# A change to a kernel

A Trainium2 kernel in raw Bass. Each change is traced through the code before it is run; then its result is given, and at the end why.

## The inputs

From the reference program:

~~~python
D_MODEL = 2048
BATCH = 1
SEQ = 256
DEPTH = 1
DN_HEADS = 16
DN_DK = 128
DN_DV = 128
DN_CONV = 4
DN_CHUNK = 64
DN_QK = DN_HEADS * DN_DK
DN_V = DN_HEADS * DN_DV
DA_HEADS = 16
DA_HEAD_DIM = 64
DA_V_DIM = 2 * DA_HEAD_DIM
DA_QK = DA_HEADS * 2 * DA_HEAD_DIM
DA_V = DA_HEADS * DA_V_DIM
Q_BLOCK = 128
D_FF = -(-8 * D_MODEL // (3 * 256)) * 256
DEEPNORM_ALPHA = (2 * DEPTH) ** 0.25
DEEPNORM_BETA = (8 * DEPTH) ** -0.25
LN_EPS = 1e-5
RMS_EPS = 1e-6
IN_SIZES = (DN_QK, DN_QK, DN_V, DN_V, DN_HEADS, DN_HEADS, DA_QK, DA_QK, DA_V, D_MODEL, D_MODEL)
D_IN = sum(IN_SIZES)
kernel_name = 'hybrid_gdn_diffattn_alibi_deepnorm'
_drawn_inputs = setup_inputs
def setup_inputs(seed: int = 0) -> dict:
    key = jax.random.key(seed)
    ks = jax.random.split(key, 16)
    f32 = jnp.float32
    bounds = _partition_bounds()
    def dense(k, shape, fan_in, gain=1.0):
        return jax.random.normal(k, shape, f32) * (gain * fan_in ** -0.5)
    col_scale = np.ones((D_IN,), np.float32)
    col_scale[bounds[2]:bounds[3]] = DEEPNORM_BETA
    col_scale[bounds[8]:bounds[9]] = DEEPNORM_BETA
    x = jax.random.normal(ks[0], (BATCH, SEQ, D_MODEL), f32)
    w_in = dense(ks[1], (DEPTH, D_MODEL, D_IN), D_MODEL) * jnp.asarray(col_scale)
    conv_w = dense(ks[2], (DEPTH, DN_CONV, 2 * DN_QK + DN_V), DN_CONV)
    a_log = jnp.log(jax.random.uniform(ks[3], (DEPTH, DN_HEADS), f32, 1.0, 16.0))
    dt = jnp.exp(jax.random.uniform(ks[4], (DEPTH, DN_HEADS), f32, math.log(1e-3), math.log(1e-1)))
    dt_bias = dt + jnp.log(-jnp.expm1(-dt))
    dn_norm_w = 1.0 + 0.02 * jax.random.normal(ks[5], (DEPTH, DN_DV), f32)
    da_lambda = 0.1 * jax.random.normal(ks[6], (DEPTH, 4, DA_HEAD_DIM), f32)
    da_norm_w = 1.0 + 0.02 * jax.random.normal(ks[7], (DEPTH, DA_V_DIM), f32)
    w_branch_a = dense(ks[8], (DEPTH, DN_V, D_MODEL), DN_V, DEEPNORM_BETA)
    w_branch_b = dense(ks[9], (DEPTH, DA_V, D_MODEL), DA_V, DEEPNORM_BETA)
    w_out = dense(ks[10], (DEPTH, D_MODEL, D_MODEL), D_MODEL, DEEPNORM_BETA)
    ln_g = 1.0 + 0.02 * jax.random.normal(ks[11], (DEPTH, 2, D_MODEL), f32)
    ln_b = 0.02 * jax.random.normal(ks[12], (DEPTH, 2, D_MODEL), f32)
    w_gate = dense(ks[13], (DEPTH, D_MODEL, D_FF), D_MODEL, DEEPNORM_BETA)
    w_up = dense(ks[14], (DEPTH, D_MODEL, D_FF), D_MODEL, DEEPNORM_BETA)
    w_down = dense(ks[15], (DEPTH, D_FF, D_MODEL), D_FF, DEEPNORM_BETA)
    return {'x': x, 'w_in': w_in, 'conv_w': conv_w, 'a_log': a_log, 'dt_bias': dt_bias,
            'dn_norm_w': dn_norm_w, 'da_lambda': da_lambda, 'da_norm_w': da_norm_w,
            'w_branch_a': w_branch_a, 'w_branch_b': w_branch_b, 'w_out': w_out,
            'ln_g': ln_g, 'ln_b': ln_b, 'w_gate': w_gate, 'w_up': w_up, 'w_down': w_down}
def setup_inputs(seed=0):
    import zlib
    import numpy as np
    out = dict(_drawn_inputs(seed))
    spreads = {}
    factors = {'a_log': 3.048, 'dn_norm_w': 8.0, 'da_lambda': 3.354, 'da_norm_w': 8.0}
    for name, (base, spread) in spreads.items():
        noise = np.random.default_rng([zlib.crc32(name.encode()), seed]).standard_normal(out[name].shape)
        drawn = base * np.exp(spread * noise) if base else spread * noise
        out[name] = __import__('jax').numpy.asarray(drawn.astype(out[name].dtype))
    for name, factor in factors.items():
        out[name] = (out[name] * factor).astype(out[name].dtype)
    return out
~~~

## The kernel

This version passes the check below. Parts that the changes do not touch are left out, as marked.

~~~python
import math
from contextlib import ExitStack
import numpy as np
import concourse.bass as bass
from concourse import mybir
F32 = mybir.dt.float32
I32 = mybir.dt.int32
F32R = mybir.dt.float32r
ALU = mybir.AluOpType
ACT = mybir.ActivationFunctionType
X = mybir.AxisListType.X
P = 128
D = 2048
SEQ = 256
TOK = SEQ // P
KC = D // P
HEADS = 16
HB = 4
NB = HEADS // HB
CH = 64
SB = 32
CONV = 4
D_FF = -(-8 * D // (3 * 256)) * 256
NG = 512
TK = 2
CONV_SLOTS = [(8, 10), (16, 18), (24, 26)]
DA_TURN = [{19: 5, 20: 2, 21: 5, 22: 4}, {25: 3, 26: 4, 28: 4, 29: 3, 30: 2}]
DA_TURN_FIRST = [{s: 2 for s in range(8, 16)}, {s: 2 for s in range(16, 24)}]
HEAD_SLOTS = [0, 6, 12, 18]
PV_SLOTS = [5, 11, 17, 23]
OH_SLOTS = [9, 15, 21, 27]
OT2_SLOTS = [11, 17, 23, 29]
CONV_LINKS, BUILD_LINKS, SCAN_LINKS, DA_LINKS = 12, 14, 7, 25
OT_SLOTS = (12, 14)
TURN = range(1, 7)
TURN_HI = 8
GAIN = (11, 13)
XP = [(0, 2), (2, 4), (4, 8), (8, 12), (12, 16)]
HALVED = 2
ROWS = range(2, 6)
WARM = 2
LATE_LO = 4
ROUNDS = 5
TPG = KC // TK
RING = 4
AHEAD = 3
ALPHA = 2.0 ** 0.25
LAMBDA_INIT = 0.8 - 0.6 * math.exp(0.0)
LN_EPS = 1e-5
RMS_EPS = 1e-6
FG = D_FF // NG
PIECES = [(0, 4), (4, 8), (8, FG)]
BODY = 4 * TPG
N_DN, N_DA = 0, NB * BODY
N_GB = N_DA + NB * BODY
N_BR = N_GB + BODY
N_OUT = N_BR + 2 * BODY
N_FFN = N_OUT + BODY
N_TILES = N_FFN + 2 * TPG * FG + 4 * (D_FF // P // TK)
LEVELS = 6
CONST = {}
# ... lines 62 to 66 left out
NCONST = _at
PARAM = {}
# ... lines 69 to 72 left out
NPARAM = _at
SC = {"beta": (0, 8), "eg": (8, 16), "tail": (16, 24), "g": (24, 32), "glo": (32, 40)}
NSC = 40
NCUR = 24
DS = {"e": (0, 8), "rinv": (8, 16), "rk": (16, 24), "ss": (24, 32), "qs": (32, 40), "os": (40, 48), "rs": (48, 56)}
NDS = 56
def build(nc, xT, xrow, weights, w_ab, consts, early, params, lam_in, ln_in, out):
    ctx = ExitStack()
    def sb(name, shape, dt=F32):
        return ctx.enter_context(nc.sbuf_tensor(name, shape, dt))
    def sem(name):
        return ctx.enter_context(nc.semaphore(name))
    with ctx:
# ... lines 86 to 88 left out
        def tmp(name, shape):
            return dn.enter_context(nc.sbuf_tensor(name, shape, F32))
        cT = tmp("cT", [P, 3, HB, SEQ])
        decm = tmp("decm", [P, 8, P])
        AT = tmp("AT", [P, 8, P])
        QKT = tmp("QKT", [P, 8, P])
        TTf = tmp("TTf", [P, 8, P])
        T = tmp("T", [P, 8, CH])
# ... lines 97 to 105 left out
        S = tmp("S", [P, HB, P])
        zs = tmp("zs", [P, 2, NG])
        g_hi, g_lo = (dn.enter_context(nc.sbuf_tensor(n, [P, 8, P], F32R)) for n in ("g_hi", "g_lo"))
        g_r = dn.enter_context(nc.sbuf_tensor("g_r", [P, TOK * HEADS], F32R))
# ... lines 110 to 123 left out
        sm = sb("sm", [P, 72])
        after_r = sb("after_r", [P, P], F32R)
        dsm = sb("dsm", [P, NDS])
        half = sb("half", [P, 8])
# ... lines 128 to 131 left out
        lnmv = sb("lnmv", [P, TOK, 2])
# ... lines 133 to 144 left out
        pg = [[ctx.enter_context(nc.psum_tensor(f"pg{a}{t}", [P, NG], F32)) for t in range(TOK)] for a in range(2)]
        B = [ctx.enter_context(nc.psum_tensor(f"B{i}", [P, NG], F32)) for i in range(4)]
        def c(name):
            a, b = CONST[name]
            return cst[:, a:b]
        def s_(name):
            a, b = SC[name]
            return cur[:, a:b]
# ... lines 153 to 155 left out
        C8 = [b[:, 0:8 * SB].rearrange("p (h d) -> p h d", h=8) for b in B]
        def conv_bank(kind, half):
            return B[1 if kind == 0 and half else 0]
        def bc(ap, n):
            return ap.unsqueeze(2).broadcast_to([P, ap.shape[1], n])
        def rep(ap, m):
            return ap.unsqueeze(1).broadcast_to([P, m, ap.shape[1]])
        def d_(name):
            a, b = DS[name]
            return dsm[:, a:b]
        def by_body(ap):
            return ap.rearrange("p (j h) -> p j h", h=HB)
        def flat(ap):
            return ap.rearrange("p a b -> p (a b)")
        def units(buf):
            return buf[:, :, :, :].rearrange("p t h d -> p (t h) d")
# ... lines 172 to 176 left out
        def xt(a, b):
            return xt4[a // 4][:, a % 4:a % 4 + b - a, :]
# ... lines 179 to 181 left out
        def ring(r):
            return whi[:, r], wlo[:, r]
        def stay(i):
            return [flat(act_b[:, f, 4 * i:4 * i + 4, :]).rearrange("p (k n) -> p k n", k=TK) for f in range(2)]
        def out_at(q):
            return stay(q) if q < RING else ring(q - RING)
        def ffn_at(f):
            return ring(f % RING) if f < RING or f >= TPG else stay(f - RING)
        LAST = 2 * (FG - 8)
        def end_at(s):
            return stay(s - 3 * LAST) if 3 * LAST <= s < 3 * LAST + 2 else ring(s % RING)
# ... lines 193 to 198 left out
        half_full = [sem(f"half_full{i}") for i in range(HALVED)]
        ab_full = sem("ab_full")
        first_hi = sem("first_hi")
        first_lo = sem("first_lo")
        zeros = sem("zeros")
        const_full = sem("const_full")
        ln_full = sem("ln_full")
        lnT_full = sem("lnT_full")
        xres_full = [sem("xres_full0"), sem("xres_full1")]
        xres_used = sem("xres_used")
        out_full = sem("out_full")
        x_hi = sem("x_hi")
        x_lo = sem("x_lo")
        once = """pe_passed pe_ab pe_abT act_ab2 dve_ab2 act_abT dve_two pe_sc0 act_pro dve_pro dve_sc0 act_tot dve_lam act_lam
            dve_lnT dve_x1 pe_x1T act_x1f act_x1T dve_x1T pe_y act_beta act_var dve_var act_root act_sig act_xn pro_chain ln_chain""".split()
        counted = """pe_conv dve_conv act_silu dve_cw act_tap
            dve_g rows pe_dt act_decay pe_ktok act_sqk dve_ktail pe_kk dve_at dve_t act_tt pe_p dve_p pe_t
            pe_p21 act_p21 pe_x21 act_x21 pe_v dve_v pe_kq dve_qk
            pe_z dve_vn pe_so act_s act_o0 pe_ks dve_r pe_o1 dve_o1 pe_qtok act_osq act_sqq
            dve_oh pe_oT act_oT dve_oT
            dve_qkT pe_s dve_s1 dve_mx act_exp dve_pd pe_pT act_pT pe_pv act_oss dve_oh2 pe_oT2
            act_oT2 dve_oT2 dve_m pe_mT dve_turn act_mT dve_mT dve_qs pool_rs dve_ss pool_rinv dve_os pool_os pool_chain conv_chain build_chain scan_chain da_chain gain_chain""".split()
        N = {n: sem(n) for n in once + counted}
        class Chain:
            def __init__(self, eng, sm_, base=0):
                self.eng, self.sem, self.base, self.n = eng, sm_, base, 0
            def mark(self, ins):
                self.n += 1
                ins.then_inc(self.sem, 1)
                return self.base + self.n
            def until(self, count):
                self.eng.wait_ge(self.sem, count)
            def __call__(self, ins):
                self.until(self.mark(ins))
        def hi(buf, k, n, t0=0, t1=SEQ):
            return buf[:, 0, bass.ds(k, n), t0:t1]
        def lo(buf, k, n, t0=0, t1=SEQ):
            return buf[:, 1, bass.ds(k, n), t0:t1]
        def ffn_walk(eng, up, down):
            n, g, cnt = N_FFN, 4 * NB + 2 + NB + 2, NB
            up(n, g, cnt, None)
            with eng.Fori(1, 4) as f:
                up(n + 2 * TPG * f, g + f, cnt + f, (act_x, 4 * (f - 1)), f - 1)
# ... lines 242 to 258 left out
        def _(sp):
            def x_in(i):
                a, b = XP[i]
                sp.dma_start(xt(a, b), xT[a // 4, :, a % 4:a % 4 + b - a, :]).then_inc(xt_full[i], 16)
            def w_in(i):
                if i < HALVED:
                    sp.dma_start(raw[:, i, 0], weights[i][:, 0:NG]).then_inc(half_full[i], 16)
                    sp.dma_start(raw[:, i, 1], weights[i][:, NG:2 * NG]).then_inc(raw_full[i], 16)
                else:
                    sp.dma_start(raw[:, i].rearrange("p k n -> p (k n)"), weights[i]).then_inc(raw_full[i], 16)
            for i in range(4):
                x_in(i)
                w_in(i)
            x_in(4)
            sp.dma_start(w_first, w_ab.rearrange("p (k c) -> p k c", c=2 * HEADS)).then_inc(ab_full, 16)
            total = weights.shape[0]
            def later(m, rs=range(RING)):
                for r in rs:
                    sp.wait_ge(hi_done, RING * m + r - RING + 1)
                    sp.wait_ge(lo_done, RING * m + r - RING + 1)
                    sp.dma_start(raw[:, r].rearrange("p k n -> p (k n)"),
                                 weights[bass.ds(RING * m + r, 1)].rearrange("o p n -> (o p) n")
                                 ).then_inc(raw_full[r], 16)
            out_m = N_OUT // RING
            later(1, range(0, 2))
            sp.dma_start(cst[:, :], consts).then_inc(const_full, 16)
            sp.dma_start(par[:, :], params).then_inc(const_full, 16)
            sp.dma_start(vda[:, 0, 0:4 * CH], lam_in).then_inc(const_full, 16)
            later(1, range(2, RING))
            with sp.Fori(2, out_m) as m:
                later(m)
            sp.wait_ge(N["dve_oT2"], 1 + HEADS)
            sp.dma_start(ln_rows, ln_in[0, 0, :, :].rearrange("a (c p) -> (a c) p", p=P)).then_inc(lnT_full, 16)
            for g in range(2):
                sp.dma_start(xres[g], xrow[g]).then_inc(xres_full[g], 16)
            for i in range(6):
                later(out_m + i)
                if i == 1:
                    sp.wait_ge(N["dve_m"], 1 + NB)
                if 1 <= i < 5:
                    a = slice((i - 1) * NG, i * NG)
                    sp.dma_start(lnp[:, :, a], ln_in[0, :, :, a]).then_inc(ln_full, 16)
                if i in (3, 5):
                    g = (i + 1) // 2
                    sp.wait_ge(xres_used, g - 1)
                    sp.dma_start(xres[g % 2], xrow[g]).then_inc(xres_full[g % 2], 16)
            at = out_m + 6
            with sp.Fori(at, total // RING) as m:
                later(m)
            sp.wait_ge(N["dve_x1"], 8)
            sp.dma_start(lnp, ln_in[1]).then_inc(ln_full, 16)
            for i in range(8):
                t, cq = divmod(i, 4)
                sp.wait_ge(N["dve_x1"], 8 + i + 1)
                sp.dma_start(out[0, t * P:(t + 1) * P, cq * NG:(cq + 1) * NG], y[:, t, cq * NG:(cq + 1) * NG]
                             ).then_inc(out_full, 16)
            sp.wait_ge(out_full, 16 * 8)
        @block.tensor
        def _(pe):
            def mm(o, l, r, start=True, stop=True):
                return nc.tensor.matmul(o, l, r, start=start, stop=stop)
# ... lines 320 to 350 left out
            def half_tile(m, at, x, k0, pair, t, first, last):
                pe.wait_ge(hi_done, m + 1)
                pe.wait_ge(lo_done, m + 1)
                for k in range(TK):
                    xh = x[:, 0, k0 + k, t * P:(t + 1) * P]
                    xl = x[:, 1, k0 + k, t * P:(t + 1) * P]
                    mm(pg[pair][t][:, :], xh, at[0][:, k, :], first and k == 0, False)
                    mm(pg[pair][t][:, :], xh, at[1][:, k, :], False, False)
                    end = mm(pg[pair][t][:, :], xl, at[0][:, k, :], False, last and k == TK - 1)
                return end
# ... lines 361 to 387 left out
            def x_ready(s):
                need = {4: 4, 6: 5}
                if s in need:
                    pe.wait_ge(x_hi, need[s])
                    pe.wait_ge(x_lo, need[s])
            def turn_conv(j, kind, half):
                pe.wait_ge(evac[[0, 1, 0][kind]], 2 * j + [1, 1, 2][kind])
                pe.wait_ge(N["dve_conv"], 1 + 6 * j + 2 * kind + (0 if kind == 0 else half))
                if kind == half == 0 and not isinstance(j, int):
                    pe.wait_ge(N["act_sqq"], 1 + j)
# ... lines 398 to 407 left out
            def dn_conv(j, s):
                for kind, slots in enumerate(CONV_SLOTS):
                    for half in range(2):
                        if s == (slots[0] if kind == 0 else slots[half]):
                            turn_conv(j, kind, half)
            def waits_end():
                pe.sem_inc(N["pe_passed"], 1)
            def sub(q):
                return slice(q * SB, (q + 1) * SB)
# ... lines 417 to 543 left out
            def da_mix(j, s):
# ... lines 545 to 553 left out
                for h, s0 in enumerate(HEAD_SLOTS):
# ... lines 555 to 564 left out
                    if s == s0 + 4:
                        pe.wait_ge(N["dve_pd"], 1 + HB * j + h + 1)
                        pe.wait_ge(N["dve_oT2"], 1 + HB * j + max(h - 1, 0))
                        pe.wait_ge(N["dve_oT"], 1 + 2 * NB)
                        for i in range(3):
                            last = nc.tensor.transpose(B[0][:, i * P:(i + 1) * P], pr[:, 0, i * P:(i + 1) * P], ident)
                        last.then_inc(N["pe_pT"], 1)
                for h in range(HB):
                    if s == OT2_SLOTS[h]:
                        pe.wait_ge(N["dve_oh2"], 1 + HB * j + h + 1)
                        pe.wait_ge(N["dve_oT2"], 1 + HB * j + h)
                        pe.wait_ge(N["act_pT"], 1 + HB * j + min(h + 2, HB))
                        pe.wait_ge(N["dve_oT"], 1 + 2 * NB)
# ... lines 578 to 580 left out
            def turn_rows(cnt, n):
                pe.wait_ge(N["dve_m"], 1 + cnt + 1)
                pe.wait_ge(N["dve_mT"], 1 + cnt)
                for t in range(TOK):
                    for i in range(4):
                        last = nc.tensor.transpose(B4[t][:, i, :], hraw[:, t, i * P:(i + 1) * P], ident)
                last.then_inc(N["pe_mT"], 1)
            def body(n, g, a, mixes=(), before=None):
                for i in range(4):
                    pair = i % 2
                    pe.wait_ge(evac[pair], g + i // 2)
                    for q in range(TPG):
                        s = i * TPG + q
                        if before:
                            before(s)
                        gemm_tile(n + s, s, a, TK * q, pair, q == TPG - 1)
                        for mix in mixes:
                            mix(s)
# ... lines 599 to 622 left out
            def pair_of_groups(n, g, regs, x1=False):
                if x1:
                    first_up(n, g)
                for i in range(1 if x1 else 0, 2):
                    pe.wait_ge(evac[i], g)
                    for q in range(TPG):
                        gemm_tile(n + i * TPG + q, q, regs[i], TK * q, i, q == TPG - 1)
            pe.wait_ge(N["dve_oT2"], 1 + HEADS)
            g0 = 4 * NB + 2
            pair_of_groups(N_BR, g0, (act_a, act_b))
            with pe.Fori(1, NB) as j:
                pair_of_groups(N_BR + 2 * TPG * j, g0 + j, (act_a, act_b))
            def merged_ready(s):
                if s in (0, TPG - 2):
                    pe.wait_ge(N["dve_mT"], 1 + NB - (s == 0))
            def turn_x1(t, cq):
                i = 4 * t + cq
                pe.wait_ge(N["act_xn"], i + 1)
                if i >= 4:
                    pe.wait_ge(N["act_x1f"], i - 3)
                for q in range(4):
                    last = nc.tensor.transpose(B4[i % 4][:, q, :],
                                               y[:, t, (4 * cq + q) * P:(4 * cq + q + 1) * P], ident)
                last.then_inc(N["pe_x1T"], 1)
# ... lines 647 to 665 left out
            def up(n, g, cnt, place, cq=None):
                pair_of_groups(n, g, (act_a, act_a), isinstance(n, int) and n == N_FFN)
            def down(piece, n, g, tiles, buf, cnt, place):
                pe.wait_ge(N["dve_mT"], 1 + cnt - 1)
                for i in range(4):
                    pe.wait_ge(evac[i % 2], g + i // 2)
# ... lines 672 to 681 left out
                    for q in range(tiles):
                        if piece == 2 and i == 0 and q == tiles - 2:
                            pe.wait_ge(N["dve_mT"], 1 + cnt)
                        gemm_tile(n + tiles * i + q, tiles * i + q, buf, TK * q, i % 2, q == tiles - 1)
                        if piece == 2 and i == 0 and q == 1:
# ... lines 687 to 689 left out
        def _(act):
            def copy(o, i, scale=1.0):
                return nc.scalar.activation(o, i, ACT.Copy, scale=scale)
            def split(n, s):
                if isinstance(n, int) and n + s + AHEAD >= N_TILES:
                    return
                rounds, r = divmod(s + AHEAD, RING)
                act.wait_ge(raw_full[r], (16 // RING) * n + 16 * (rounds + 1))
                act.wait_ge(tile_used, n + s)
                copy(whi[:, r], raw[:, r]).then_inc(hi_done, 1)
            def split_to(m, used, at):
                act.wait_ge(raw_full[m % RING], 16 * (m // RING + 1))
                act.wait_ge(tile_used, used)
                copy(at[0], raw[:, m % RING]).then_inc(hi_done, 1)
            def x_in(i):
                a, b = XP[i]
                act.wait_ge(xt_full[i], 16)
                copy(act_x[:, 0, a:b, :], xt(a, b)).then_inc(x_hi, 1)
            def w_in(i):
                if i < HALVED:
                    act.wait_ge(half_full[i], 16)
                    copy(whi[:, i, 0], raw[:, i, 0]).then_inc(first_hi, 1)
                    act.wait_ge(raw_full[i], 16)
                    copy(whi[:, i, 1], raw[:, i, 1]).then_inc(hi_done, 1)
                else:
                    act.wait_ge(raw_full[i], 16)
                    copy(whi[:, i], raw[:, i]).then_inc(hi_done, 1)
# ... lines 717 to 751 left out
            def rows_out(pair, dst, func=ACT.Copy, scale=1.0):
                for t in range(TOK):
                    last = nc.scalar.activation(dst(t), pg[pair][t][:, :], func, scale=scale)
                last.then_inc(evac[pair], 1)
            def dn_evac(n, i, j):
                act.wait_ge(tile_used, n)
                if i < 3:
                    act.wait_ge(N["pe_conv"], 1 + 6 * j + 2 * i)
                    rows_out(i % 2, lambda t: hraw[:, t, :])
                else:
                    act.wait_ge(N["dve_oh"], 1 + 2 * j)
                    rows_out(1, lambda t: zs[:, t, :], ACT.Silu)
            def dn_conv(j, s):
                for kind, slots in enumerate(CONV_SLOTS):
                    if s in slots:
                        half = slots.index(s)
                        act.wait_ge(N["pe_conv"], 1 + 6 * j + 2 * kind + half + 1)
                        if half == 0:
                            act.wait_ge(N[("pe_ks", "pe_v", "pe_qtok")[kind]], 1 + (1, 2, 1)[kind] * j)
# ... lines 771 to 839 left out
            def body(n, evac_fn, mixes=()):
                for s in range(BODY):
                    split(n, s)
                    for mix in mixes:
                        mix(s)
                    if s % TPG == TPG - 1:
                        evac_fn(n + s + 1, s // TPG)
# ... lines 847 to 866 left out
            def da_mix(j, s):
# ... lines 868 to 876 left out
                for h, s0 in enumerate(HEAD_SLOTS):
# ... lines 878 to 887 left out
                    if s == OT2_SLOTS[h]:
                        act.wait_ge(N["pe_oT2"], 1 + HB * j + h + 1)
                        copy(hi(act_b, HB * j + h, 1), B[0][:, 0:SEQ].unsqueeze(1)).then_inc(N["act_oT2"], 1)
            body(N_DA, lambda n, i: da_evac(n, i, 0, True),
                 [lambda s: dn_scan(NB - 1, s, True)])
# ... lines 893 to 895 left out
            def gb_evac(n, i):
                act.wait_ge(tile_used, n)
                rows_out(i % 2, lambda t: gates[:, 1, t, NG * i:NG * i + NG], ACT.Copy if i < 2 else ACT.Sigmoid)
            def gates_late(s):
                if 24 <= s < 30:
                    a, i = divmod(s - 24, 4)
                    if s == 24:
                        act.wait_ge(evac[0], 4 * NB + 2)
                        act.wait_ge(evac[1], 4 * NB + 1)
                    g = gates[:, a, :, NG * i:NG * i + NG]
                    nc.scalar.activation(g, g, ACT.Sigmoid).then_inc(N["act_sig"], 1)
            body(N_GB, gb_evac, [lambda s: da_mix(NB - 1, s), gates_late])
            def turn_rows(n, place):
                buf, k = place
                act.wait_ge(N["pe_mT"], 1 + n + 1)
                for t in range(TOK):
                    copy(hi(buf, k, 4, t * P, (t + 1) * P), B4[t]).then_inc(N["act_mT"], 1)
            def split_turned(n, place):
                act.wait_ge(N["dve_turn"], 1 + n + 1)
                copy(hi(*place, 4), turned).then_inc(N["act_mT"], 2)
            def pair_of_groups(n, after):
                for s in range(2 * TPG):
                    split(n, s)
                    if s == TURN_HI and after:
                        after()
            pair_of_groups(N_BR, None)
            with act.Fori(1, NB) as j:
                pair_of_groups(N_BR + 2 * TPG * j, lambda: split_turned(j - 1, (act_x, 4 * (j - 1))))
            def normalize(i, t, cq):
                act.wait_ge(N["act_var"], TOK * i + t + 1)
                yv = y[:, t, cq * NG:(cq + 1) * NG]
                nc.scalar.activation(yv, yv, ACT.Identity, bias=sm[:, 60 + t:61 + t], scale=sm[:, 58 + t:59 + t]
                                     ).then_inc(N["act_xn"], 1)
            def gain_x1(t, cq):
                i = 4 * t + cq
                act.wait_ge(N["pe_x1T"], i + 1)
                if i == 0:
                    act.wait_ge(N["dve_lnT"], 1)
                if i >= 4:
                    act.wait_ge(N["dve_x1T"], i - 3)
                for q in range(4):
                    k = 4 * cq + q
                    last = nc.scalar.activation(xf[i % 4][:, q, :], B4[i % 4][:, q, :], ACT.Identity,
                                                bias=lnT[:, KC + k:KC + k + 1], scale=lnT[:, k:k + 1])
                last.then_inc(N["act_x1f"], 1)
            def round_x1(t, cq):
                i = 4 * t + cq
                act.wait_ge(N["act_x1f"], i + 1)
                copy(act_a[:, 0, 4 * cq:4 * cq + 4, t * P:(t + 1) * P], xf[i % 4]).then_inc(N["act_x1T"], 1)
            def split_ffn(f):
                split_to(N_FFN + f, N_FFN + f - TPG + 1, ffn_at(f))
            for s in range(2 * TPG + 5):
                split(N_OUT, s)
                if s == 1:
                    turn_rows(0, (act_x, 4 * (NB - 1)))
            for q in range(TPG):
                split_to(N_OUT + 3 * TPG + q, N_OUT + min(2 * TPG + 5 + q, 3 * TPG), out_at(q))
            split_ffn(0)
            split_ffn(1)
            normalize(0, 0, 0)
            normalize(0, 0, 1)
            split_ffn(2)
            normalize(0, 0, 2)
            normalize(0, 0, 3)
            gain_x1(0, 0)
            round_x1(0, 0)
            split_ffn(3)
            for cq in range(1, 4):
                gain_x1(0, cq)
                split_ffn(cq + 3)
                round_x1(0, cq)
            normalize(0, 1, 0)
            normalize(0, 1, 1)
            split_ffn(7)
            gain_x1(1, 0)
            normalize(0, 1, 2)
            round_x1(1, 0)
            gain_x1(1, 1)
            normalize(0, 1, 3)
            round_x1(1, 1)
            for cq in range(2, 4):
                gain_x1(1, cq)
                round_x1(1, cq)
            for f in range(8, 12):
                split_ffn(f)
            def up(n, g, cnt, place, cq=None):
                first = isinstance(n, int) and n == N_FFN
                for s in range(TPG - 1 if first else 0, 2 * TPG):
                    if not first or s > TPG:
                        split(n, s)
                    if s == TURN_HI and place:
                        split_turned(cnt - 2, place)
                    if s == TPG - 1:
                        act.wait_ge(tile_used, n + TPG)
                        act.wait_ge(N["dve_m"], 1 + cnt)
                        if first:
                            act.wait_ge(N["dve_x1T"], 8)
                        for t in range(TOK):
                            last = nc.scalar.activation(vda[:, t, :], pg[0][t][:, :], ACT.Silu)
                        last.then_inc(evac[0], 1)
            def down(piece, n, g, tiles, buf, cnt, place):
                for s in range(4 * tiles):
                    if piece < 2:
                        split(n, s)
                    elif s + AHEAD < 4 * tiles:
                        split_to(n + s + AHEAD, n + min(s, 3 * tiles), end_at(s + AHEAD))
                    if piece < 2 and s == TURN_HI:
                        split_turned(cnt - 2, place)
                    if piece == 2 and s == 1:
                        turn_rows(1, place)
                    if piece == 2 and s == 3 * tiles:
                        nc.scalar.activation(sm[:, 66:67], sm[:, 56:57], ACT.Sqrt)
            ffn_walk(act, up, down)
            for t in range(TOK):
                act.wait_ge(N["dve_var"], t + 1)
                nc.scalar.activation(sm[:, 58 + t:59 + t], sm[:, 56 + t:57 + t], ACT.Sqrt).then_inc(N["act_root"], 1)
        @block.gpsimd
        def _(pool):
            G = nc.gpsimd
            for n in counted:
                pool.sem_inc(N[n], 1)
            ch = Chain(pool, N["pool_chain"], 1)
            def root(o, x):
                a = half[:, 0:x.shape[1]]
                for i in range(3):
                    ch(G.tensor_tensor(a, o, o, ALU.mult))
                    ch(G.tensor_tensor(a, a, x, ALU.mult))
                    ch(G.tensor_scalar(a, a, -0.5, 1.5, ALU.mult, ALU.add))
                    last = G.tensor_tensor(o, a, o, ALU.mult)
                    if i < 2:
                        ch(last)
                return last
            for j in range(NB + 1):
                if j > 0:
                    pool.wait_ge(N["dve_qs"], 1 + j)
                    root(d_("rs"), d_("qs")).then_inc(N["pool_rs"], 1)
                if j < NB:
                    pool.wait_ge(N["dve_ss"], 1 + j + 1)
                    ch(root(d_("rk"), d_("ss")))
                    G.tensor_tensor(d_("rinv"), d_("rk"), d_("ss"), ALU.mult).then_inc(N["pool_rinv"], 1)
            for i in range(HEADS):
                pool.wait_ge(N["dve_os"], 1 + i + 1)
                root(sm[:, 48:50], sm[:, 42:44]).then_inc(N["pool_os"], 1)
        @block.vector
        def _(dve):
            V = nc.vector
            def tt(o, a, b, op):
                return V.tensor_tensor(o, a, b, op)
            def ts(o, a, s1, op0, s2=None, op1=None):
                if op1 is None:
                    return V.tensor_scalar(o, a, s1, None, op0)
                return V.tensor_scalar(o, a, s1, s2, op0, op1)
            def stt(o, a, s, b, op0, op1):
                return V.scalar_tensor_tensor(out=o, in0=a, scalar=s, in1=b, op0=op0, op1=op1)
            def seed(o, x):
                return ts(o.bitcast(I32), x.bitcast(I32), -0.5, ALU.mult, float(0x5F3759DF), ALU.add)
            def split(n, s):
                if isinstance(n, int) and n + s + AHEAD >= N_TILES:
                    return
                r = (s + AHEAD) % RING
                dve.wait_ge(hi_done, n + s + AHEAD + 1)
                dve.wait_ge(tile_used, n + s)
                tt(wlo[:, r], raw[:, r], whi[:, r], ALU.subtract).then_inc(lo_done, 1)
            def split_to(m, used, at):
                dve.wait_ge(hi_done, m + 1)
                dve.wait_ge(tile_used, used)
                tt(at[1], raw[:, m % RING], at[0], ALU.subtract).then_inc(lo_done, 1)
# ... lines 1063 to 1066 left out
            def x_in(i):
                a, b = XP[i]
                dve.wait_ge(x_hi, i + 1)
                tt(act_x[:, 1, a:b, :], xt(a, b), act_x[:, 0, a:b, :], ALU.subtract).then_inc(x_lo, 1)
            def w_in(i):
                if i < HALVED:
                    dve.wait_ge(first_hi, i + 1)
                    tt(wlo[:, i, 0], raw[:, i, 0], whi[:, i, 0], ALU.subtract).then_inc(first_lo, 1)
                    dve.wait_ge(hi_done, i + 1)
                    tt(wlo[:, i, 1], raw[:, i, 1], whi[:, i, 1], ALU.subtract).then_inc(lo_done, 1)
                else:
                    dve.wait_ge(hi_done, i + 1)
                    tt(wlo[:, i], raw[:, i], whi[:, i], ALU.subtract).then_inc(lo_done, 1)
# ... lines 1080 to 1105 left out
                    V.tensor_copy(after_r[:, :], c("after"))
# ... lines 1107 to 1151 left out
            def g_next(j):
                dve.wait_ge(N["rows"], 1 + j)
                V.tensor_copy(gcur[:, :].unsqueeze(1), scal[:, bass.ds(j, 1), NCUR:NSC]).then_inc(N["dve_g"], 1)
            def dn_conv(j, s):
# ... lines 1156 to 1161 left out
                for kind, slots in enumerate(CONV_SLOTS):
# ... lines 1163 to 1165 left out
                    link = Chain(dve, N["conv_chain"], 1 + CONV_LINKS * j + 2 * (2 * kind + half))
                    dve.wait_ge(N["act_tap"], 1 + 6 * j + 2 * kind + half + 1)
                    for back in range(1, CONV):
                        for i in range(2):
# ... lines 1170 to 1177 left out
            def dn_build(j, s, ch):
# ... lines 1179 to 1182 left out
                if s == 13:
# ... lines 1184 to 1188 left out
                    ch(tt(d_("e"), d_("e"), s_("beta"), ALU.mult))
                    seed(d_("rk"), d_("ss")).then_inc(N["dve_ss"], 1)
                if s == 14:
                    dve.wait_ge(N["act_decay"], 1 + j + 1)
# ... lines 1193 to 1227 left out
                if s in (20, 22):
                    t = (s - 20) // 2
                    dve.wait_ge(N["pe_v"], 1 + 2 * j + t + 1)
                    if t == 0:
                        dve.wait_ge(N["pool_rinv"], 1 + j + 1)
                    tt(vr[:, t], B4[0], bc(d_("rinv")[:, HB * t:HB * (t + 1)], P), ALU.mult).then_inc(N["dve_v"], 1)
                if s in (28, 29):
# ... lines 1235 to 1238 left out
            def dn_scan(j, s, ch, alone=False):
# ... lines 1240 to 1256 left out
                if s == 6:
# ... lines 1258 to 1263 left out
                    ch(stt(d_("qs"), d_("os"), 1.0 / P, d_("qs"), ALU.mult, ALU.add))
                    seed(d_("rs"), d_("qs")).then_inc(N["dve_qs"], 1)
                if s == 10:
                    dve.wait_ge(N["pool_rs"], 1 + j + 1)
                    for t in range(TOK):
                        tt(od[:, t], od[:, t], bc(d_("rs")[:, HB * t:HB * (t + 1)], P), ALU.mult
# ... lines 1270 to 1275 left out
            def body(n, mixes=()):
                for s in range(BODY):
                    split(n, s)
                    for mix in mixes:
                        mix(s)
            def chained(name, base, fn, j, links, slots=BODY, **more):
                ch = Chain(dve, N[name], 1 + base)
                def run(s):
                    fn(j, s, ch, **more)
                    if s == slots - 1:
                        assert ch.n == links, (name, ch.n)
                return run
# ... lines 1288 to 1292 left out
            def da_mix(j, s, ch):
# ... lines 1294 to 1297 left out
                for h, s0 in enumerate(HEAD_SLOTS):
                    if s == s0:
# ... lines 1300 to 1307 left out
                        ch(V.tensor_reduce(sm[:, 26:28], pr[:, :, P:3 * P], X, ALU.max))
                        ts(sm[:, 28:32], sm[:, 24:28], -1.0, ALU.mult).then_inc(N["dve_mx"], 1)
                    if s == s0 + 2:
                        dve.wait_ge(N["act_exp"], 1 + HB * j + h + 1)
# ... lines 1312 to 1320 left out
                for h in range(HB):
                    if s == PV_SLOTS[h]:
                        dve.wait_ge(N["act_oss"], 1 + HB * j + h + 1)
                        ch(ts(sm[:, 42:44], sm[:, 40:42], 1.0 / P, ALU.mult, RMS_EPS, ALU.add))
                        seed(sm[:, 48:50], sm[:, 42:44]).then_inc(N["dve_os"], 1)
                    if s == OH_SLOTS[h]:
                        dve.wait_ge(N["pool_os"], 1 + HB * j + h + 1)
                        dve.wait_ge(N["pe_oT2"], 1 + HB * j + h)
                        ch(tt(oh[:, :, :], B[3][:, 0:SEQ].rearrange("p (t d) -> p t d", t=TOK), bc(sm[:, 48:50], P),
# ... lines 1330 to 1332 left out
                    if s == OT2_SLOTS[h]:
                        dve.wait_ge(N["act_oT2"], 1 + HB * j + h + 1)
                        tt(lo(act_b, HB * j + h, 1), B[0][:, 0:SEQ].unsqueeze(1), hi(act_b, HB * j + h, 1), ALU.subtract
                           ).then_inc(N["dve_oT2"], 1)
            blocks_in = hraw[:, :, :].rearrange("p t (c b x) -> p t c b x", c=4, x=SB)
            def blocks_out(dst):
                return dst.rearrange("p c (t a x) -> p t c a x", t=TOK, x=SB)
# ... lines 1340 to 1360 left out
            def turn_rows(cnt, place):
                buf, k = place
                for t in range(TOK):
                    dve.wait_ge(N["act_mT"], 1 + 2 * cnt + t + 1)
                    ins = tt(lo(buf, k, 4, t * P, (t + 1) * P), B4[t], hi(buf, k, 4, t * P, (t + 1) * P), ALU.subtract)
                ins.then_inc(N["dve_mT"], 1)
            def turn_blocks(cnt, s, place):
                if s == TURN[0]:
                    dve.wait_ge(N["dve_m"], 1 + cnt + 1)
                    dve.wait_ge(N["act_mT"], 1 + 2 * cnt)
                if s in TURN:
                    at = 3 * (s - TURN[0])
# ... lines 1373 to 1376 left out
                    if s == TURN[-1]:
                        ins.then_inc(N["dve_turn"], 1)
                if s == TURN_HI + 1:
                    dve.wait_ge(N["act_mT"], 1 + 2 * cnt + 2)
                    tt(lo(*place, 4), turned, hi(*place, 4), ALU.subtract).then_inc(N["dve_mT"], 1)
            def branch(n, j, turn):
                for s in range(2 * TPG):
# ... lines 1384 to 1386 left out
                    if s == TPG - 1:
                        dve.wait_ge(tile_used, n + s + 1)
                        dve.wait_ge(N["dve_qkT"], 1 + 2 * NB)
                        dve.wait_ge(N["dve_turn"], 1 + j)
                        for t in range(TOK):
                            ins = tt(hraw[:, t, :], pg[0][t][:, :], gates[:, 0, t, bass.ds(NG * j, NG)], ALU.mult)
                        ins.then_inc(evac[0], 1)
                    if s == 2 * TPG - 1:
# ... lines 1395 to 1398 left out
                        dve.wait_ge(evac[1], 4 * NB + 2 + j + 1)
                        tt(hraw[:, :, :], hraw[:, :, :], vda[:, :, :], ALU.add).then_inc(N["dve_m"], 1)
            dve.wait_ge(N["act_sig"], 6)
            branch(N_BR, 0, False)
# ... lines 1403 to 1415 left out
                        for b in range(4):
                            ins = V.transpose(lnT[b * SB:(b + 1) * SB, :], ln_rows[:, b * SB:(b + 1) * SB])
                        ins.then_inc(N["dve_lnT"], 1)
                if g == 2:
                    for q in range(AHEAD, TPG):
                        split_to(N_OUT + 3 * TPG + q, N_OUT + 3 * TPG, out_at(q))
                dve.wait_ge(tile_used, N_OUT + (g + 1) * TPG)
                dve.wait_ge(xres_full[g % 2], 16 * (g // 2 + 1))
                for t in range(TOK):
                    ins = stt(y[:, t, g * NG:(g + 1) * NG], xres[g % 2][:, t, :], ALPHA, pg[g % 2][t][:, :],
                              ALU.mult, ALU.add)
                ins.then_inc(evac[g % 2], 1)
                dve.wait_ge(evac[g % 2], 4 * NB + 2 + NB + g // 2 + 1)
                for t in range(TOK):
                    ins = V.bn_stats(lnst[:, t, g, :], y[:, t, g * NG:(g + 1) * NG])
                ins.then_inc(xres_used, 1)
            lnc = Chain(dve, N["ln_chain"])
            def mean_var(t):
                lnc(V.bn_aggr(lnmv[:, t, :], lnst[:, t, :, :].rearrange("p g s -> p (g s)")))
                lnc(ts(sm[:, 56 + t:57 + t], lnmv[:, t, 1:2], LN_EPS, ALU.add))
                lnc(seed(sm[:, 58 + t:59 + t], sm[:, 56 + t:57 + t]))
            def newton(t):
                a, o, x = sm[:, 64:65], sm[:, 58 + t:59 + t], sm[:, 56 + t:57 + t]
                lnc(stt(a, o, -0.5, o, ALU.mult, ALU.mult))
                lnc(tt(a, a, x, ALU.mult))
                lnc(stt(o, a, 1.5, o, ALU.add, ALU.mult))
            def shift(t):
                stt(sm[:, 60 + t:61 + t], lnmv[:, t, 0:1], -1.0, sm[:, 58 + t:59 + t], ALU.mult, ALU.mult
                    ).then_inc(N["act_var"], 1)
            def finish(t):
                def centre(cq):
                    a = slice(cq * NG, (cq + 1) * NG)
                    return lnc.mark(stt(y[:, t, a], y[:, t, a], lnmv[:, t, 0:1], lnp[:, 0, a], ALU.subtract, ALU.mult))
                o, x, tmp = sm[:, 58 + t:59 + t], sm[:, 56 + t:57 + t], sm[:, 64:65]
                lnc(V.bn_aggr(lnmv[:, t, :], lnst[:, t, :, :].rearrange("p g s -> p (g s)")))
                ts(x, lnmv[:, t, 1:2], LN_EPS, ALU.add).then_inc(N["dve_var"], 1)
                centre(0)
                centre(1)
                dve.wait_ge(N["act_root"], t + 1)
                dve.wait_ge(N["dve_var"], t + 1)
                k = lnc.mark(V.reciprocal(o, o))
                centre(2)
                lnc.until(k)
# ... lines 1459 to 1467 left out
            def split_x1(t, cq):
                i = 4 * t + cq
                dve.wait_ge(N["act_x1T"], i + 1)
                tt(act_a[:, 1, 4 * cq:4 * cq + 4, t * P:(t + 1) * P], xf[i % 4],
                   act_a[:, 0, 4 * cq:4 * cq + 4, t * P:(t + 1) * P], ALU.subtract).then_inc(N["dve_x1T"], 1)
            def split_ffn(f):
                split_to(N_FFN + f, N_FFN + f - TPG + 1, ffn_at(f))
            def last_group(t):
                yv = y[:, t, 3 * NG:4 * NG]
                ins = stt(yv, xres[1][:, t, :], ALPHA, pg[1][t][:, :], ALU.mult, ALU.add)
                if t == 1:
                    ins.then_inc(evac[1], 1)
                    dve.wait_ge(evac[1], 4 * NB + 2 + NB + 2)
                else:
                    lnc(ins)
                lnc(V.bn_stats(lnst[:, t, 3, :], yv))
                mean_var(t)
            dve.wait_ge(N["pe_y"], 1)
            dve.wait_ge(xres_full[1], 32)
            last_group(0)
            for _ in range(3):
                newton(0)
            shift(0)
            split_ffn(0)
            split_ffn(1)
            split_ffn(2)
            split_x1(0, 0)
            split_ffn(3)
            dve.wait_ge(tile_used, N_FFN)
            last_group(1)
            split_x1(0, 1)
            newton(1)
            newton(1)
            split_ffn(4)
            split_x1(0, 2)
            newton(1)
            shift(1)
            split_ffn(5)
            split_x1(0, 3)
            split_ffn(6)
            split_ffn(7)
            for cq in range(4):
                split_x1(1, cq)
            for f in range(8, 12):
                split_ffn(f)
            def up(n, g, cnt, place, cq=None):
                first = isinstance(n, int) and n == N_FFN
                for s in range(TPG + 1 if first else 0, 2 * TPG):
                    split(n, s)
                    if place:
                        turn_blocks(cnt - 1, s, place)
                    if cq is not None and s in GAIN:
                        t, a = GAIN.index(s), bass.ds(NG * cq, NG)
                        dve.wait_ge(ln_full, 64)
                        dve.wait_ge(N["pe_x1T"], 8)
                        tt(y[:, t, a], y[:, t, a], lnp[:, 0, a], ALU.mult).then_inc(N["gain_chain"], 1)
                        dve.wait_ge(N["gain_chain"], 1 + TOK * cq + t + 1)
                        tt(y[:, t, a], y[:, t, a], lnp[:, 1, a], ALU.add).then_inc(N["dve_x1"], 1)
                dve.wait_ge(tile_used, n + 2 * TPG)
                dve.wait_ge(evac[0], g + 1)
                dve.wait_ge(N["pe_mT"], 1 + 1)
                dve.wait_ge(N["dve_turn"], cnt)
                for t in range(TOK):
                    ins = tt(hraw[:, t, :], pg[1][t][:, :], vda[:, t, :], ALU.mult)
                ins.then_inc(N["dve_m"], 1)
                dve.wait_ge(N["dve_m"], 1 + cnt + 1)
                dve.sem_inc(evac[1], 1)
            def down_half(piece, n, g, i, tiles, cnt, place):
# ... lines 1536 to 1580 left out
            def down(piece, n, g, tiles, buf, cnt, place):
                if piece == 2:
                    down_last(n, g, tiles, cnt, place)
                else:
                    for i in range(2):
                        down_half(piece, n, g, i, tiles, cnt, place)
# ... lines 1587 to 1593 left out
    def put(name, a):
        out[:, slice(*CONST[name])] = a
# ... lines 1596 to 1615 left out
def _tiles(w):
    k, n = w.shape
    return w.reshape(k // (TK * P), TK, P, n // NG, NG).transpose(3, 0, 2, 1, 4).reshape(n // NG, k // (TK * P), P, TK * NG)
def kernel(**inputs):
# ... lines 1620 to 1639 left out
    def ups(f0, f1):
        for f in range(f0, f1):
            stream.append(wg[f])
            stream.append(wu[f])
    def down(p):
        f0, f1 = PIECES[p]
        for g in range(4):
            stream.append(wd[g][2 * f0:2 * f1])
# ... lines 1648 to 1655 left out
    def wide(v):
        return np.broadcast_to(v.reshape(1, -1), (P, v.size))
# ... lines 1658 to 1670 left out
    for name, v in data.items():
        arrays["in_" + name] = np.ascontiguousarray(v)
        aps.append(nc.dram_tensor("in_" + name, v.shape, mybir.dt.from_np(v.dtype), kind="ExternalInput").ap())
    aps.append(nc.dram_tensor("out", (1, SEQ, D), F32, kind="ExternalOutput").ap())
# ... lines 1675 to 1678 left out
~~~

## The check

Each version is built for the chip and then run in the instruction-level simulator with its race detector on. The run must end, and the outputs must be finite and agree with the reference within bounds. A version can fail by a data race, a semaphore race, a deadlock, NaN or inf, wrong values, a read of memory that it has not written, or a refusal by the build. The simulator fills memory that was never written with NaN and refuses most reads of bytes that still belong to an earlier tile. The race detector takes semaphore waits and drains, with what follows from them, as order. Queue order serves between TensorE's matmuls and transposes, except in the row-tile case below; on another engine it does not order a compute instruction's write after an earlier compute instruction's read, whatever the distance. It also counts as data races, when nothing orders them, two engines on one PSUM bank and 32-partition quadrant, reads included; two matmuls from different row tiles of one tiling mode into one bank and quadrant; and two Pool instructions in which different Q7 cores both read or both write the same 16 partitions, the cores being counted from each operand's start partition. A wait on an engine's compute instruction covers its earlier compute instructions. Most reads of SBUF or PSUM bytes last written under another tensor's name are refused, padding included.

## Change 1, to the kernel above

~~~diff
--- before.py
+++ after.py
@@ -217,7 +217,7 @@
             pe_z dve_vn pe_so act_s act_o0 pe_ks dve_r pe_o1 dve_o1 pe_qtok act_osq act_sqq
             dve_oh pe_oT act_oT dve_oT
             dve_qkT pe_s dve_s1 dve_mx act_exp dve_pd pe_pT act_pT pe_pv act_oss dve_oh2 pe_oT2
-            act_oT2 dve_oT2 dve_m pe_mT dve_turn act_mT dve_mT dve_qs pool_rs dve_ss pool_rinv dve_os pool_os pool_chain conv_chain build_chain scan_chain da_chain gain_chain""".split()
+            act_oT2 dve_oT2 dve_m pe_mT dve_turn act_mT dve_mT dve_qs pool_rs dve_ss pool_rinv dve_os pool_os dve_seed pool_chain conv_chain build_chain scan_chain da_chain gain_chain""".split()
         N = {n: sem(n) for n in once + counted}
         class Chain:
             def __init__(self, eng, sm_, base=0):
@@ -962,17 +962,19 @@
             split_ffn(3)
             for cq in range(1, 4):
                 gain_x1(0, cq)
-                split_ffn(cq + 3)
+                if cq < 3:
+                    split_ffn(cq + 3)
                 round_x1(0, cq)
+            split_ffn(6)
             normalize(0, 1, 0)
-            normalize(0, 1, 1)
             split_ffn(7)
             gain_x1(1, 0)
+            round_x1(1, 0)
+            normalize(0, 1, 1)
             normalize(0, 1, 2)
-            round_x1(1, 0)
             gain_x1(1, 1)
+            round_x1(1, 1)
             normalize(0, 1, 3)
-            round_x1(1, 1)
             for cq in range(2, 4):
                 gain_x1(1, cq)
                 round_x1(1, cq)
@@ -1036,6 +1038,12 @@
             for i in range(HEADS):
                 pool.wait_ge(N["dve_os"], 1 + i + 1)
                 root(sm[:, 48:50], sm[:, 42:44]).then_inc(N["pool_os"], 1)
+            pool.wait_ge(N["dve_seed"], 1 + 1)
+            pool.wait_ge(N["act_var"], 1)
+            ch(root(sm[:, 59:60], sm[:, 57:58]))
+            k = half[:, 0:1]
+            ch(G.tensor_tensor(k, lnmv[:, 1, 0:1], sm[:, 59:60], ALU.mult))
+            G.tensor_scalar(sm[:, 61:62], k, -1.0, 0.0, ALU.mult, ALU.add).then_inc(N["act_var"], 1)
         @block.vector
         def _(dve):
             V = nc.vector
@@ -1434,6 +1442,8 @@
                 lnc(V.bn_aggr(lnmv[:, t, :], lnst[:, t, :, :].rearrange("p g s -> p (g s)")))
                 lnc(ts(sm[:, 56 + t:57 + t], lnmv[:, t, 1:2], LN_EPS, ALU.add))
                 lnc(seed(sm[:, 58 + t:59 + t], sm[:, 56 + t:57 + t]))
+                if t == 1:
+                    dve.sem_inc(N["dve_seed"], 1)
             def newton(t):
                 a, o, x = sm[:, 64:65], sm[:, 58 + t:59 + t], sm[:, 56 + t:57 + t]
                 lnc(stt(a, o, -0.5, o, ALU.mult, ALU.mult))
@@ -1496,12 +1506,8 @@
             dve.wait_ge(tile_used, N_FFN)
             last_group(1)
             split_x1(0, 1)
-            newton(1)
-            newton(1)
             split_ffn(4)
             split_x1(0, 2)
-            newton(1)
-            shift(1)
             split_ffn(5)
             split_x1(0, 3)
             split_ffn(6)
~~~

### Trace

1. The diff, in its order.
 - A new semaphore `dve_seed` joins `counted`.
 - ACT: `split_ffn(6)` moves behind `round_x1(0, 3)`. `normalize(0, 1, 1)` moves behind `split_ffn(7)`, `gain_x1(1, 0)` and `round_x1(1, 0)`. `round_x1(1, 1)` moves ahead of `normalize(0, 1, 3)`.
 - Pool: after the head loop come two waits, a `root` on `sm[:, 59:60]` with `sm[:, 57:58]`, a product into `half[:, 0:1]`, and a scale into `sm[:, 61:62]` that increments `act_var`.
 - DVE: `mean_var(1)` ends with `sem_inc(N["dve_seed"], 1)`.
 - DVE: three `newton(1)` and `shift(1)` go.

2. Value of `dve_seed`. Pool runs `for n in counted: pool.sem_inc(N[n], 1)`, so the base is 1. `mean_var` is called only from `last_group`, printed once with t=0 and once with t=1, so DVE adds exactly 1. Pool waits for `1 + 1` = 2, which needs both increments, and Pool's own is earlier in its stream. No other increment can stand in.

3. Does the bare `sem_inc` signal a finished seed? The Trainium skill's PSUM page warns that an increment by a sequencer instruction does not show completion of earlier engine work. Here the line before is `lnc(seed(...))`, and `Chain.__call__` does `self.until(self.mark(ins))`. The sequencer has therefore waited for the seed's own completion increment. `bn_aggr` and the LN_EPS add are chained in the same way. `lnmv[:, 1]`, `sm[:, 57]` and `sm[:, 59]` are all landed.

4. Value of `act_var`. It is in `once`, so its base is 0. `shift(0)` gives 1; Pool gives the second. ACT's `normalize` waits for `TOK * i + t + 1`: 1 for t=0, 2 for t=1. Could Pool's increment be the one that meets the wait for 1? Pool itself executes `pool.wait_ge(N["act_var"], 1)` first, so its increment follows DVE's. The two increments are ordered and each wait has one meaning.

5. Pool instructions, neighbour by neighbour. `root` takes `a = half[:, 0:1]`, since x has one column. Trip i=0: a=o*o (chained), a=a*x (chained), a=-0.5a+1.5 (chained), o=a*o (chained). Trip i=1 is the same. At i=2 the last product is returned and the caller wraps it in `ch(...)`. That is 12 links. The product into `k` is link 13, waited on before the `tensor_scalar` reads k. Every write over `half[:, 0:1]` follows a completed read. All operands start at partition 0 and cover 128 partitions; cores keep their own slices.

6. First write of `half` against the last head's root, whose final product is not chained on Pool. That product increments `pool_os`; DVE waits `pool_os >= 1 + HB*j + h + 1` at slot 27 for the last head, which is 17. That wait precedes `last_group(1)` on DVE, hence the `dve_seed` increment. Pool's wait on `dve_seed` carries the order back, so the write after read is ordered.

7. Legality and writers. `lnmv`, `sm` and `half` are F32 SBUF tensors; GpSimd is barred from PSUM only. `tensor_tensor` mult and two-immediate `tensor_scalar` are forms already in `root`. `lnmv[:, 1, 0:1]` is [P, 1], the same shape as `sm[:, 59:60]`. Its bytes come from `bn_aggr`, under that name.

8. Arithmetic. `newton` computes a=-0.5*o*o, a*=x, o=(a+1.5)*o; `root` computes o*(1.5-0.5*o*o*x), three times in both cases. `shift` gives -(mean)*o; Pool gives (mean*o)*(-1)+0. Only rounding can differ.

9. Do later writers collide with Pool's accesses? `finish(1)` rewrites `lnmv[:, 1]` and `sm[:, 57]`, and ACT rewrites `sm[:, 59]` with Sqrt. DVE's `split_x1(1, cq)` waits for `act_x1T` of 5 to 8, whose increments sit on ACT behind the wait `act_var >= 2`. Pool's last instruction made that increment, with its earlier ones chained. DVE's `finish`, in `down`/after, comes later still; the ACT Sqrt also lies behind `normalize`'s wait. Part of `finish` is left out, but its entry is printed.

10. Removed block: nine `lnc` waits plus `shift(1)`'s signal. Did they protect anything else on DVE? Following writes are `split_ffn` into low halves, guarded by `hi_done` and `tile_used`, and `split_x1` into `act_a[:, 1]`. None of these overwrites what a recent DVE instruction reads: in this stretch `xf`, `raw` and `whi` are written by others, who wait on `dve_x1T`, `lo_done` or `tile_used`. `sm[:, 64:65]` is next written in `finish`, after chained `newton(0)` uses. Later `lnc` counts come from `lnc.n`, so fewer links shift marks consistently.

11. Does ACT still see a landed y for t=1? `last_group(1)` waits on `evac[1]` after the product and chains `bn_stats`, all before `dve_seed`. ACT reaches it through Pool and `act_var >= 2`. Columns of groups 0 to 2 were written and read earlier on DVE, and those waits cover them.

12. ACT reorder, counts. `act_xn` for t=1 runs 5, 6, 7, 8 in cq order. `act_x1f` and `act_x1T` also stay in i order. `gain_x1(1, 0)`, i=4, needs `pe_x1T >= 5`; PE's `turn_x1(1, 0)` needs `act_xn >= 5`, given by `normalize(0, 1, 0)`, and `act_x1f >= 1`. `gain_x1(1, 1)` needs `act_xn >= 6`, whose normalize is before it. For i=6, 7 and 8 are already issued.

13. Is `xf[0]` free at i=4? `dve_x1T >= 1` says `split_x1(0, 0)` finished, and that had waited for `act_x1T >= 1`, so ACT's own earlier read is finished too. Moving `round_x1(1, 0)` forward only reads sooner, after its wait `act_x1f >= 5`.

14. Deadlock over tiles. `split_ffn(6)` needs `tile_used >= N_FFN - 1` and its raw slot, refilled after `lo_done` of tile 2; DVE reaches that without `act_var`. `split_ffn(7)` needs `N_FFN` and the slot of tile 3; DVE's `split_ffn(3)` waits only for `act_x1T >= 1` ahead of it, given earlier. PE's order in `first_up` is left out. Yet tile 6 was already behind `gain_x1(0, 3)`, and tile 7 comes before `gain_x1(1, 0)` as before. The one normalize newly placed after a gain, (1, 1), serves `turn_x1(1, 1)` first, a later transpose if PE keeps count order, as `pe_x1T` demands.

15. Pool's new wait is reachable: DVE's `last_group(1)` waits for `tile_used >= N_FFN`, with all eight out-projection splits issued before it on ACT, and for nothing from Pool beyond the heads. ACT blocks at `normalize(0, 1, 0)` only until DVE and Pool, neither needing ACT past `act_x1T >= 1` and tile 3, deliver. The cycle does not close.

16. Weighing. No fault was met. The riskiest new access is Pool's in-place update of `sm[:, 59:60]` between DVE's seed and ACT's scale read; `lnc(seed(...))` before the `dve_seed` increment, and `act_var >= 2` in `normalize`, close it. The remaining doubt is PE's hidden order in `first_up`. The forecast is that the version passes.

Verdict before the run: it passes the check (chance of passing: 90 in 100).

### Result

The version passed the check. It also gave the right result on a Trainium2 chip.

## Why change 1 passed

A near version deadlocked:

~~~text
DeadlockException: Deadlock detected!
simulate(): machine quiescent with 18 timeline(s) still parked — deadlock:
  core 0 I-11178: parked on SemWait { wait: SyncWait { sync_type: semaphore, id: 151, ant_name: Some("act_var"), wait_mode: sem_ge_imm, wait_value: Some(2), wait_reg: None }, receive_overhead_ns: 35 }
  core 0 I-13315: parked on SemWait { wait: SyncWait { sync_type: semaphore, id: 104, ant_name: Some("hi_done"), wait_mode: sem_ge_imm, wait_value: Some(392), wait_reg: None }, receive_overhead_ns: 11 }
[cut]
~~~

From that version to this one:

~~~diff
--- before.py
+++ after.py
@@ -1040,5 +1040,5 @@
                 root(sm[:, 48:50], sm[:, 42:44]).then_inc(N["pool_os"], 1)
             pool.wait_ge(N["dve_seed"], 1 + 1)
-            pool.wait_ge(N["act_var"], 1 + 1)
+            pool.wait_ge(N["act_var"], 1)
             ch(root(sm[:, 59:60], sm[:, 57:58]))
             k = half[:, 0:1]
~~~

The easiest place to break was Pool's wait on `act_var`, a semaphore that Pool itself must raise. It is in `once`, so it starts at 0. `shift(0)` on DVE makes it 1. `shift(1)` is gone, and the second increment is Pool's own, on the `tensor_scalar` that writes `sm[:, 61:62]`. The passing version waits for `pool.wait_ge(N["act_var"], 1)`, which DVE meets alone. This wait also puts Pool's increment after DVE's, so ACT's waits for 1 and 2 each have one meaning.

The near version waited for `1 + 1`. That value needs the increment four statements further down Pool's own stream. The message shows a parked wait for `act_var` to reach 2. Likely either Pool's wait or ACT's `normalize(0, 1, 0)` is the instruction named, and both would stand there. The other wait, `hi_done` 392, is tile 391, that is N_FFN + 7 with N_FFN = 384. ACT issues `split_ffn(7)` only after `normalize(0, 1, 0)`, so its consumer on DVE or PE starves. The rule comes from the code's own counts, and the message confirms it.

The seed's data is covered separately: `lnc(seed(...))` waits for completion before `dve.sem_inc(N["dve_seed"], 1)`.

The trace in hindsight. The forecast was right. Step 4 decided it: base 0, DVE gives 1, Pool the second after waiting for 1. Steps 3 and 6 close the data handover; recounted, the links are 12 and 13, and `pool_os` is 17. One slip, without effect on the verdict: step 15 says "all eight out-projection splits", but `tile_used >= N_FFN` needs all 32 tiles from N_OUT = 352 to 383; eight are only those of the `split_to` loop. Steps 14 and 16 leaned on PE's order in the left-out `first_up`, step 9 partly on the left-out `finish`. The result settles both doubts for the simulator, and the chip gave the right result as well.

To carry over. When the last producer of a shared counting semaphore moves to another engine, recount its base and each increment, and check that the engine's own wait before its increment asks for nothing that needs this or a later increment in its own stream.
